# A change to a kernel

A Trainium2 kernel in Tile. Each change is traced through the code before it is run; then its result is given, and at the end why.

## The inputs

From the reference program:

~~~python
D_MODEL = 1024
BATCH = 1
SEQ = 256
DEPTH = 1
DEC_BATCH = 1
DEC_SEQ = 1024
PAST_LEN = 256
GRID_W = 64
MIX_WIDTH = D_MODEL
CONV_WIDTH = MIX_WIDTH // 2
SSD_WIDTH = MIX_WIDTH - CONV_WIDTH
SSD_HEAD_DIM = 64
SSD_HEADS = SSD_WIDTH // SSD_HEAD_DIM
SSD_GROUPS = 2
HEADS_PER_GROUP = SSD_HEADS // SSD_GROUPS
D_STATE = 128
CHUNK = 128
KSIZE = 3
D_FF = 2816
N_MOD = 6
EPS = 1e-6
SSD_CONV_CH = SSD_WIDTH + 2 * SSD_GROUPS * D_STATE
D_IN_PROJ = 3 * CONV_WIDTH + 2 * SSD_WIDTH + 2 * SSD_GROUPS * D_STATE + 2 * SSD_HEADS
kernel_name = "hybrid_shortconv_ssd_convffn_diffusion_step"
_drawn_inputs = setup_inputs
def setup_inputs(seed: int = 0) -> dict:
    key = jax.random.key(seed)
    ks = jax.random.split(key, 32)
    f32 = jnp.float32
    nrm = lambda k, shp, s: jax.random.normal(k, shp, f32) * s
    dt0 = jnp.exp(jax.random.uniform(ks[14], (DEPTH, 2, SSD_HEADS), f32, np.log(1e-3), np.log(1e-1)))
    return {
        "x_prompt": nrm(ks[0], (BATCH, SEQ, D_MODEL), 1.0),
        "x_sample": nrm(ks[1], (DEC_BATCH, DEC_SEQ, D_MODEL), 1.0),
        "state_ssd_fwd": nrm(ks[2], (DEC_BATCH, DEPTH, SSD_HEADS, SSD_HEAD_DIM, D_STATE), 0.5),
        "state_ssd_bwd": nrm(ks[3], (DEC_BATCH, DEPTH, SSD_HEADS, SSD_HEAD_DIM, D_STATE), 0.5),
        "c": nrm(ks[4], (DEC_BATCH, D_MODEL), 1.0),
        "c_ctx": nrm(ks[5], (D_MODEL,), 1.0),
        "g_norm1": 1.0 + nrm(ks[6], (DEPTH, D_MODEL), 0.02),
        "g_norm2": 1.0 + nrm(ks[7], (DEPTH, D_MODEL), 0.02),
        "w_ada": nrm(ks[8], (DEPTH, D_MODEL, N_MOD * D_MODEL), 0.5 * D_MODEL ** -0.5),
        "b_ada": nrm(ks[9], (DEPTH, N_MOD * D_MODEL), 0.02),
        "w_in": nrm(ks[10], (DEPTH, D_MODEL, D_IN_PROJ), D_MODEL ** -0.5),
        "w_conv_short": nrm(ks[11], (DEPTH, KSIZE, CONV_WIDTH), KSIZE ** -0.5),
        "w_conv_ssd": nrm(ks[12], (DEPTH, KSIZE, SSD_CONV_CH), KSIZE ** -0.5),
        "b_conv_ssd": nrm(ks[13], (DEPTH, SSD_CONV_CH), 0.02),
        "dt_bias": jnp.log(jnp.expm1(dt0)),
        "a_log": jnp.log(jax.random.uniform(ks[15], (DEPTH, 2, SSD_HEADS), f32, 1.0, 16.0)),
        "d_skip": 1.0 + nrm(ks[16], (DEPTH, SSD_HEADS), 0.1),
        "g_ssd_norm": 1.0 + nrm(ks[17], (DEPTH, SSD_WIDTH), 0.02),
        "w_out": nrm(ks[18], (DEPTH, MIX_WIDTH, D_MODEL), MIX_WIDTH ** -0.5),
        "w_up": nrm(ks[19], (DEPTH, D_MODEL, 2 * D_FF), D_MODEL ** -0.5),
        "w_ffn_conv": nrm(ks[20], (DEPTH, KSIZE, KSIZE, 2 * D_FF), KSIZE ** -1.0),
        "b_ffn_conv": nrm(ks[21], (DEPTH, 2 * D_FF), 0.02),
        "w_down": nrm(ks[22], (DEPTH, D_FF, D_MODEL), D_FF ** -0.5),
        "g_final": 1.0 + nrm(ks[23], (D_MODEL,), 0.02),
    }
def setup_inputs(seed=0):
    import zlib
    import numpy as np
    out = dict(_drawn_inputs(seed))
    spreads = {}
    factors = {'g_norm2': 8.0, 'd_skip': 3.871, 'g_ssd_norm': 8.0, 'b_ffn_conv': 8.0, 'g_final': 2.9}
    for name, (base, spread) in spreads.items():
        noise = np.random.default_rng([zlib.crc32(name.encode()), seed]).standard_normal(out[name].shape)
        drawn = base * np.exp(spread * noise) if base else spread * noise
        out[name] = __import__('jax').numpy.asarray(drawn.astype(out[name].dtype))
    for name, factor in factors.items():
        out[name] = (out[name] * factor).astype(out[name].dtype)
    return out
~~~

## The kernel

This version passes the check below. Parts that the changes do not touch are left out, as marked.

~~~python
import numpy as np
import concourse.bass as bass
import concourse.tile as tile
from concourse import mybir
F32 = mybir.dt.float32
F32R = mybir.dt.float32r
AF = mybir.ActivationFunctionType
ALU = mybir.AluOpType
PSUM = bass.MemoryType.PSUM
DRAM = bass.MemoryType.DRAM
P = 128
D = 1024
KT = D // P
TP, TS = 256, 1024
TT = TP + TS
L = 128
NH = 8
HD = 64
N_IN = 24
N_FF = 22
GW = 64
EPS = 1e-6
TA = TP + 7 * GW
TB = TT - TA
OA = TP + 6 * GW
OB = TT - OA
GROUPS = [4, 4, 4, 4, 3, 3]
N_LOOP = 2
N_BOUND = 4
_SM = [("g1", 8), ("g2", 8), ("gf", 8), ("wcs", 12), ("wcx", 24), ("bcx", 8), ("dsk", 4),
       ("gsd", 4), ("wff", 44 * 9), ("bff", 44), ("bada", 48), ("cc", 16)]
def _sm_offsets():
    out, o = {}, 0
    for n, w in _SM:
        out[n] = (o, o + w)
        o += w
    return out, o
SMO, SMW = _sm_offsets()
class Norm:
    pass
def body(nc, tc, A):
    cnt = [0]
    def T(pool, shape, tag, bufs, dt=F32):
# ... lines 44 to 49 stand in the diff
        g.__exit__(None, None, None)
    act = nc.scalar.activation
    V = nc.vector
    dma = nc.sync.dma_start
    def tt(out, a, b, op, eng=None):
        (eng or V).tensor_tensor(out=out, in0=a, in1=b, op=op)
    def stt(out, a, s, b, op0, op1):
        V.scalar_tensor_tensor(out=out, in0=a, scalar=s, in1=b, op0=op0, op1=op1)
    def ts(out, a, s1, s2, op0, op1):
        V.tensor_scalar(out=out, in0=a, scalar1=s1, scalar2=s2, op0=op0, op1=op1)
    g_dr, dr = open_pool("dr", space=DRAM)
    g_con, con = open_pool("con")
    g_wst, wst = open_pool("wst")
    sm = T(con, [P, SMW], "sm", 1)
    wff0, wff1 = SMO["wff"]
    dma(sm[:, wff1:], A["sm"][:, wff1:])
    dma(sm[:, 0:wff0], A["sm"][:, 0:wff0])
    def smv(n):
        a, b = SMO[n]
        return sm[:, a:b]
    cst = T(con, [P, 128 + 40], "cst", 1)
    dma(cst, A["cst"][:, : 128 + 40])
# ... lines 72 to 74 left out
    dma(rows, A["rows"])
    ones = T(con, [P, P], "ones", 1)
    V.memset(ones, 1.0)
    epsc = T(con, [P, 1], "epsc", 1)
    V.memset(epsc, EPS)
    arow = T(con, [40, 1], "arow", 1)
    act(arow, rows[:, 0:1], AF.Exp)
    ts(arow, arow, -1.0, None, ALU.mult, ALU.bypass)
    sc = T(con, [P, KT, 32], "sc", 1)
    V.memset(sc, 0.0)
    act(sc[:, :, 0:2], smv("cc").rearrange("p (k v) -> p k v", v=2), AF.Silu)
    mod = T(con, [P, 48, 2], "mod", 1)
# ... lines 87 to 93 stand in the diff
    def pacc():
        return T(ps, [P, 1024], "acc", 2)
    def pst():
        return T(ps, [P, 512], "yp", 1)
    def psa():
        return T(ps, [P, 512], "sa", 3)
    def wload(src, lo_eng, raw=None):
        if raw is None:
            raw = T(wst, [P, KT, P], "raw", 2)
        dma(raw, src)
        hi = T(wst, [P, KT, P], "whi", 3, F32R)
        act(hi, raw, AF.Copy)
# ... lines 106 to 120 stand in the diff
        pt = [psa(), psa()]
        for k in range(KT):
            w = wt()
            dma(w, A["w_ada"][k * P:(k + 1) * P, (cc - 2) * 1024:(cc - 1) * 1024])
            q = 32 * (k % 4)
            for i in range(2):
                nc.tensor.matmul(pt[i][q:q + 32, :], sc[:, k, :], w[:, i * 512:(i + 1) * 512],
                                 start=k < 4, stop=k >= 4, skip_group_check=True,
                                 tile_position=(0, q))
        for i in range(2):
            s = T(cv, [P, 1024], "cv", 4)
            act(s[:, 0:512], pt[i], AF.Copy)
            tp = psa()
            for b in range(4):
                nc.tensor.transpose(tp[:, b * P:(b + 1) * P], s[:, b * P:(b + 1) * P], ident)
            b0 = cc * 8 + i * 4
            V.tensor_reduce(out=mod[:, b0:b0 + 4, :],
                            in_=tp.rearrange("p (b g v) -> p b v g", b=4, g=4)[:, :, 0:2, :],
                            axis=mybir.AxisListType.X, op=ALU.add)
            tt(mod[:, b0:b0 + 4, :], mod[:, b0:b0 + 4, :],
               smv("bada")[:, b0:b0 + 4].unsqueeze(2).broadcast_to([P, 4, 2]), ALU.add)
    def make_aff(i, blk, g):
        stt(aff[:, i], mod[:, blk * 8:(blk + 1) * 8, :], 1.0,
            smv(g).unsqueeze(2).broadcast_to([P, KT, 2]), ALU.add, ALU.mult)
    def col(blk, k, v):
        return mod[:, blk * 8 + k, v:v + 1]
    def after(a, b):
        tc.add_manual_dep(a.ins, b.ins.name, mybir.DependencyInfo(
            mybir.DependencyClass.NoSync, mybir.DependencyReason.DATA), reason="table order")
    def lnexp_table(prev):
        t = nc.scalar.preload_act_table_set("natural_log_exp_and_others")
        after(t, prev)
        return t
    def rstd(out, acc_ap, n, psf, width, prev, behind=None):
        tab = lnexp_table(prev)
        for a in range(0, n, 512):
            b = min(n, a + 512)
            pp = psf()
            mm = nc.tensor.matmul(pp[:, 0:b - a], ones, acc_ap[:, a:b], start=True, stop=True)
            if behind is not None:
                after(mm, behind)
            ln = act(out[:, a:b], pp[:, 0:b - a], AF.Ln, scale=1.0 / width, bias=epsc)
            after(ln, tab)
        return act(out, out, AF.Exp, scale=-0.5)
    xT = A["xT"]
    xp = [T(cv, [P, 4, TP], "xl", 2) for _ in range(2)]
# ... lines 167 to 177 left out
    xs = [T(nrm, [P, TS], "x", 8) for _ in range(KT)]
    pr_s = [psa(), psa()]
    for k in range(KT):
        dma(xs[k], xT[:, k, TP:TT])
        q = T(cv, [P, TS], "cv", 4)
        sq = act(q, xs[k], AF.Square)
# ... lines 184 to 186 left out
        if k < 6:
            tt(q, q, qe, ALU.add)
        for i in range(2):
            nc.tensor.matmul(pr_s[i], ones, q[:, i * 512:(i + 1) * 512], start=k == 1, stop=k == KT - 1)
    tab = lnexp_table(sq)
    rp = T(cv, [P, TP], "cv", 4)
    rs = T(cv, [P, TS], "cv", 4)
    for r, a, b, src in ((rp, 0, TP, pr_p[:, 0:TP]), (rs, 0, 512, pr_s[0]), (rs, 512, TS, pr_s[1])):
        after(act(r[:, a:b], src, AF.Ln, scale=1.0 / D, bias=epsc), tab)
        act(r[:, a:b], r[:, a:b], AF.Exp, scale=-0.5)
    for q in range(2):
        tt(xp[q], xp[q], rp.unsqueeze(1).broadcast_to([P, 4, TP]), ALU.mult)
    wdt = T(sd, [P, 640], "toks", 1)[:, 0:KT * 32].rearrange("p (k r) -> p k r", r=32)
    dma(wdt, A["w_dt"])
    hp_hi = [T(sd, [P, 4, TP], "bc", 4, F32R) for _ in range(2)]
    hp_lo = [T(sd, [P, 4, TP], "bc", 4, F32R) for _ in range(2)]
    hs_hi, hs_lo = [], []
# ... lines 204 to 216 stand in the diff
        tp = pst()
        for b in range(2):
            nc.tensor.transpose(tp[:, b * P:(b + 1) * P], s[:, b * P:(b + 1) * P], ident)
        V.tensor_reduce(out=modv[:, 0:2, k],
                        in_=tp[:, 0:2 * P].rearrange("p (b g v) -> p b v g", b=2, g=4)[:, :, 0:2, :],
                        axis=mybir.AxisListType.X, op=ALU.add)
        tt(modv[:, 0:2, k], modv[:, 0:2, k], badav[:, 0:2, k].unsqueeze(2).broadcast_to([P, 2, 2]),
           ALU.add)
        ts(aff[:, 0, k], modv[:, 1, k], 1.0, smv("g1")[:, k:k + 1], ALU.add, ALU.mult)
    def dtmm(pd, ks, h, n):
        for k in ks:
# ... lines 228 to 234 left out
    pd_s = [psa(), psa()]
    ada_block(0)
    for k in range(KT):
        raw = T(wst, [P, N_LOOP, P], "raw", 2)
        dma(raw, A["w_l"][k])
        wh = T(wst, [P, N_LOOP, P], "whi", 3, F32R)
        act(wh, raw, AF.Copy)
        wl = T(wst, [P, N_LOOP, P], "wlo", 3, F32R)
# ... lines 243 to 247 left out
        hi = T(hsp, [P, TS], "h", 16, F32R)
        act(hi, x, AF.Identity, scale=aff[:, 0, k, 1:2], bias=col(0, k, 1))
        ts(x, x, aff[:, 0, k, 1:2], col(0, k, 1), ALU.mult, ALU.add)
        lo = T(hsp, [P, TS], "h", 16, F32R)
# ... lines 252 to 254 left out
        if k == 0:
            pps = [[pp[:, 0:512], pp[:, 512:1024]] for pp in (pacc(), pacc())]
        for t, pp in enumerate(pps):
            for n, (wt, ht) in enumerate(((wh, hi), (wh, lo), (wl, hi))):
                for i in range(2):
                    nc.tensor.matmul(pp[i], wt[:, t, :], ht[:, i * 512:(i + 1) * 512],
                                     start=k == 0 and n == 0, stop=k == KT - 1 and n == 2)
        q, i = k // 4, k % 4
        act(hp_hi[q][:, i], xp[q][:, i], AF.Identity, scale=aff[:, 0, k, 0:1], bias=col(0, k, 0))
        ts(xp[q][:, i], xp[q][:, i], aff[:, 0, k, 0:1], col(0, k, 0), ALU.mult, ALU.add)
        if i == 3:
            dtmm(pd_s, range(k - 3, k + 1), lambda k: xs[k], TS)
            tt(hp_lo[q], xp[q], hp_hi[q].bitcast(F32), ALU.subtract, nc.gpsimd)
    class S:
        pass
    sets = []
    for name, t0, n, v in (("p", 0, TP, 0), ("s", TP, TS, 1)):
        s = S()
        s.name, s.t0, s.T, s.v, s.nc, s.n = name, t0, n, v, n // L, 0
        s.chunks = [(a, min(a + 512, n)) for a in range(0, n, 512)]
        s.csd = T(dr, [2, 2, 4, n], f"csd{name}", 1)
        s.sbd = T(dr, [s.nc, P, 512], f"sbd{name}", 1)
# ... lines 277 to 282 stand in the diff
        s.n += 1
        wh, wl = wload(A["w_in"][m], lo_eng, T(nrm, [P, KT, P], "x", 8) if s.name == "p" else None)
        pp = psa() if s.name == "p" and s.n <= 2 else pacc()
        outs = []
        for a, b in s.chunks:
            outs.append((pp[:, a:b], (lambda k, a=a, b=b: s.hi(k)[:, a:b]),
                         (lambda k, a=a, b=b: s.lo(k)[:, a:b])))
        ends = mm3(outs, wh, wl, KT)
        mid_mm[0] = ends[KT // 2 - 1]
        last_mm.append(ends[-1])
        return pp[:, 0:s.T]
    def conv1d_sb(out, u, w, n):
        stt(out[:, 1:n], u[:, 0:n - 1], w[0], out[:, 1:n], ALU.mult, ALU.add)
        stt(out[:, 0:n - 1], u[:, 1:n], w[2], out[:, 0:n - 1], ALU.mult, ALU.add)
    def xbc(s, i, out, lo_eng):
        w = [smv("wcx")[:, i * 3 + t:i * 3 + t + 1] for t in range(3)]
        b = smv("bcx")[:, i:i + 1]
        if s.name == "s" and i < N_LOOP:
            u = pps[i]
            for c in range(2):
                act(out[:, c * 512:(c + 1) * 512], u[c], AF.Identity, scale=w[1], bias=b)
            stt(out[:, 1:513], u[0], w[0], out[:, 1:513], ALU.mult, ALU.add)
            stt(out[:, 513:TS], u[1][:, 0:511], w[0], out[:, 513:TS], ALU.mult, ALU.add)
            stt(out[:, 0:511], u[0][:, 1:512], w[2], out[:, 0:511], ALU.mult, ALU.add)
            stt(out[:, 511:TS - 1], u[1], w[2], out[:, 511:TS - 1], ALU.mult, ALU.add)
        else:
            pp = proj(s, 16 + i, lo_eng)
            act(out, pp, AF.Identity, scale=w[1], bias=b)
            conv1d_sb(out, pp, w, s.T)
        if s.name == "s":
            act(out, out, AF.Silu)
# ... lines 314 to 321 stand in the diff
        p1 = proj(s, j, lo_eng)
        u = T(cv, [P, n], "cv", 4)
        act(u, p1, AF.Copy)
        yield
        p2 = proj(s, 8 + j, lo_eng)
        tt(u, p2, u, ALU.mult)
        v = T(cv, [P, n], "cv", 4)
        act(v, u, AF.Copy, scale=w[1])
        conv1d_sb(v, u, w, n)
        yield
        p3 = proj(s, 4 + j, lo_eng)
        tt(v, p3, v, ALU.mult)
        hi = T(cv, [P, n], "xl", 2, F32R)
        act(hi, v, AF.Copy)
        lo = T(cv, [P, n], "xl", 2, F32R)
        tt(lo, v, hi.bitcast(F32), ALU.subtract)
        dma(oad[j, 0, :, s.t0:s.t0 + n], hi.bitcast(F32))
        dma(oad[j, 1, :, s.t0:s.t0 + n], lo.bitcast(F32))
        yield
    def dtcopy(s, pd):
        d4 = T(wst, [P, s.T], "raw", 2) if s.name == "s" else T(cv, [P, s.T], "cv", 4)
# ... lines 343 to 345 left out
    def dtstage(s, d4, behind):
        n = s.T
        v = T(cv, [40, n], "cv", 4)
        for a, b in s.chunks:
            p2 = psa()
            mm = nc.tensor.matmul(p2[0:40, 0:b - a], sel, d4[:, a:b], start=True, stop=True)
# ... lines 352 to 354 left out
        tab = lnexp_table(vi)
# ... lines 356 to 364 left out
        act(w, lw, AF.Exp, scale=-1.0)
# ... lines 366 to 393 left out
    def dttok(s, v, e2, ce):
        s.tok = T(sd, [P, s.nc, 2, 40], f"tok{s.name}", 1)
        for c0 in range(0, s.nc, 4):
            cn = min(4, s.nc - c0)
            tp = psa()
            for c in range(cn):
                for i, src in enumerate((v, e2)):
                    o = (c * 2 + i) * 40
                    mm = nc.tensor.transpose(tp[:, o:o + 40], src[:, (c0 + c) * L:(c0 + c + 1) * L],
                                             ident[0:40, 0:40])
                    if c0 == c == i == 0:
                        after(mm, last_mm[-1])
            act(s.tok[:, c0:c0 + cn].rearrange("p c i r -> p (c i r)"), tp[:, 0:cn * 80], AF.Copy)
        dg = T(cv, [40, 8, 40], "cv", 4)
        for i in range(s.nc):
            V.tensor_scalar(out=dg[:, i, :], in0=ident[0:40, 0:40], scalar1=ce[:, i:i + 1],
                            scalar2=None, op0=ALU.mult)
        pdx = psa()
        nc.tensor.matmul(pdx[:, 0:s.nc * 40], ones[0:40, :],
                         dg[:, 0:s.nc].rearrange("p c r -> p (c r)"), start=True, stop=True)
        s.dec = T(sd, [P, s.nc, 40], f"dec{s.name}", 1)
        act(s.dec.rearrange("p c r -> p (c r)"), pdx[:, 0:s.nc * 40], AF.Exp)
    sw = [None]
    def tok_major(s, c, want_raw, r0):
        cl = slice(c * L, (c + 1) * L)
        xt = psa()
        for j in range(4):
            nc.tensor.transpose(xt[:, j * P:(j + 1) * P], s.X[j][:, cl], ident)
        bt = psa()
        for g in range(2):
# ... lines 424 to 435 stand in the diff
        ad = psa()
        for g in range(2):
            nc.tensor.matmul(ad[:, g * 256:(g + 1) * 256], btok[:, g, :],
                             xd[:, g * 256:(g + 1) * 256], start=True, stop=True)
        new = T(sw[0], [P, 512], tag, 3 if tag == "sb" else 3)
        if st is None:
            act(new, ad, AF.Copy)
        else:
            tt(new.rearrange("p (h q) -> p h q", q=HD), st.rearrange("p (h q) -> p h q", q=HD),
               s.dec[:, c, r0:r0 + 8].unsqueeze(2).broadcast_to([P, NH, HD]), ALU.mult)
            tt(new, ad, new, ALU.add)
        return new
    def ssd_pass1(s):
        st = [None]
        def step(c):
            if st[0] is not None:
                dma(s.sbd[c], st[0])
            if c > 0 or s.name == "p":
                btok, xd, _ = tok_major(s, c, False, 32)
                st[0] = state_step(s, c, st[0], btok, xd, 32, "sb")
            if c == 0 and s.name == "p":
                dma(A["o_stb"], st[0])
        if s.name == "s":
            st[0] = T(sw[0], [P, 512], "sb", 3)
            dma(st[0], A["st"][:, 1])
        return [lambda c=c: step(c) for c in range(s.nc - 1, -1, -1)]
    def ssd_pass2(s, fill):
# ... lines 463 to 466 left out
        def front(c):
            cl = slice(c * L, (c + 1) * L)
# ... lines 469 to 483 left out
        def prep(u, g):
# ... lines 485 to 490 left out
            for a in range(2):
                for h in range(4):
                    r = 32 * a + 4 * g + h
                    act(wm[:, a * 4 + h, :], wm[:, a * 4 + h, :], AF.Exp,
                        bias=s.tok[:, u.c, 0, r:r + 1])
# ... lines 496 to 501 left out
        def output(u, g, behind):
            wm, csb = u.wm[g]
            if g == 0:
                u.yp = T(ps, [P, 4, L], "yp", 1)
            for hh in range(4):
                h = 4 * g + hh
                o = u.yp[64 * (h % 2):64 * (h % 2) + 64, h // 2, :]
                mms = [(u.xtok, wm[:, hh, :])]
                if u.sf is not None:
                    mms.append((u.sf, csb[:, hh, :]))
                if u.sb is not None:
                    mms.append((u.sb, csb[:, 4 + hh, :]))
                for i, (lt, rr) in enumerate(mms):
                    mm = nc.tensor.matmul(o, lt[:, h * HD:(h + 1) * HD], rr, start=i == 0,
                                          stop=i == len(mms) - 1, tile_position=(0, 64 * (h % 2)))
                    if behind is not None and hh == i == 0:
                        after(mm, behind)
            for j in range(2 * g, 2 * g + 2):
                stt(s.X[j][:, u.cl], s.X[j][:, u.cl], smv("dsk")[:, j:j + 1], u.yp[:, j, :],
                    ALU.mult, ALU.add)
        u = front(0)
        us = [(u, 0), (u, 1)]
# ... lines 524 to 530 stand in the diff
                us.append((u, i % 2))
                prep(*us[-1])
        if s.name == "p":
            dma(A["o_stf"], sf[0])
    PV, PG = nc.vector, nc.gpsimd
    SP.hi = lambda k: hp_hi[k // 4][:, k % 4]
    SP.lo = lambda k: hp_lo[k // 4][:, k % 4]
    xall = T(xy, [P, 4, TP], "xp", 1)
    bcall = T(sd, [P, 4, TP], "bcp", 1)
    SP.X = [xall[:, i] for i in range(4)]
    bcp = [bcall[:, i] for i in range(4)]
# ... lines 542 to 548 stand in the diff
    for i in range(8):
        xbc(SP, i, (SP.X + bcp)[i], PG if i % 3 else PV)
        if i == 5:
            pd_p = [psa()]
            dtmm(pd_p, range(KT), lambda k: xp[k // 4][:, k % 4], TP)
# ... lines 554 to 559 stand in the diff
            dts = dtstage(SP, d4_p, silu)
    for j in range(4):
        for _ in outa(SP, j, PG):
# ... lines 563 to 581 stand in the diff
        for j in range(4):
            zproj(SS, j, PG)
            yield
# ... lines 585 to 678 stand in the diff
            if k == 0:
                st.acc = T(nt, [P, TA], "nacc", 1)[:, 0:n]
                act(st.acc, x, AF.Square)
            else:
                q = T(nt, [P, TA], "nq", 2)[:, 0:n]
                st.sq = act(q, x, AF.Square)
                tt(st.acc, st.acc, q, ALU.add)
        def fin():
            st.r = T(nt, [P, TA], "nr", 1)[:, 0:n]
            rstd(st.r, st.acc, n, pdn, D, st.sq)
        return [lambda k=k: step(k) for k in range(KT)] + [fin]
    def norm2_steps(t0, n, parts, alloc, done):
        st = Norm()
        def step(k):
            t = T(nt, [P, TA], "nq", 2)[:, 0:n]
            tt(t, x1[k][:, t0:t0 + n], st.r, ALU.mult)
            hi, lo = alloc(k, 0), alloc(k, 1)
            for c, a, b, v in parts:
                act(hi[:, a:b], t[:, a:b], AF.Identity, scale=aff[:, 1, k, v:v + 1], bias=col(3, k, v))
                ts(t[:, a:b], t[:, a:b], aff[:, 1, k, v:v + 1], col(3, k, v), ALU.mult, ALU.add)
# ... lines 699 to 713 stand in the diff
    def norm2_b_steps():
        def alloc(k, i):
            return T(nt, [P, TB], "nh", 2, F32R)
        def done(k, hi, lo):
            dma(h2d[k, 0], hi.bitcast(F32))
            dma(h2d[k, 1], lo.bitcast(F32))
        return norm2_steps(TA, TB, [(0, 0, TB, 1)], alloc, done)
    def up(blk, m, h2s):
        wh, wl = wload(A["w_up"][m], PG)
        pp = pacc2()
        parts = PARTS_A if blk == 0 else PARTS_B
        outs = []
        for c, a, b, v in parts:
            outs.append((pp[:, c:c + b - a], (lambda k, a=a, b=b: h2s[k][0][:, a:b]),
                         (lambda k, a=a, b=b: h2s[k][1][:, a:b])))
        mm3(outs, wh, wl, KT)
        w = [smv("wff")[:, m * 9 + t:m * 9 + t + 1] for t in range(9)]
        bias = smv("bff")[:, m:m + 1]
        cc = T(ff, [P, 768], "cc", 4)
        def tap(o, u, t):
            stt(o, u, w[t], o, ALU.mult, ALU.add)
# ... lines 735 to 767 left out
    NO = OA
    assert OA == OB == 640
    def up_pair(blk, gi, j, h2s, between):
# ... lines 771 to 776 left out
        if gi % 2 == 0:
            hi, lo = [T(yb, [P, NO], "yb", 8, F32R) for _ in range(2)]
        else:
            hi, lo = [T(ff, [P, NO], "g2", 8, F32R) for _ in range(2)]
# ... lines 781 to 784 left out
    def down(blk, gi, gs, ms):
        nj = GROUPS[gi]
        j0 = sum(GROUPS[:gi])
        t0 = 0 if blk == 0 else OA
        for m in ms:
# ... lines 790 to 792 left out
            wh = T(ff, [P, 4, P], "dhi", 2, F32R)[:, 0:nj]
            act(wh, raw, AF.Copy)
            wl = T(ff, [P, 4, P], "dlo", 2, F32R)[:, 0:nj]
            tt(wl, raw, wh.bitcast(F32), ALU.subtract, PG)
            for a, b, v in DPARTS[blk]:
                o = pdn()[:, 0:b - a]
                mm3([(o, (lambda k: gs[k][0][:, a:b]), (lambda k: gs[k][1][:, a:b]))], wh, wl, nj)
                xx = x1[m][:, t0 + a:t0 + b]
                stt(xx, o, col(5, m, v), xx, ALU.mult, ALU.add)
    def final_steps(t0, n):
        st = Norm()
        def step(k):
            t = T(nt, [P, TA], "nq", 2)[:, 0:n]
            stt(t, x1[k][:, t0:t0 + n], smv("gf")[:, k:k + 1], st.r, ALU.mult, ALU.mult)
            dma(A["o_y"][k, :, t0:t0 + n], t)
        return stat_steps(t0, n, st) + [lambda k=k: step(k) for k in range(KT)]
    def down_last(gi, gs):
        nj = GROUPS[gi]
        j0 = sum(GROUPS[:gi])
        assert 2 * nj <= KT
        ws = []
        for m in range(0, KT, 2):
            raw = T(wst, [P, KT, P], "raw", 2)
            for i in range(2):
                off = (j0 * KT + (m + i) * nj) * P * P
                dma(raw[:, i * nj:(i + 1) * nj],
                    A["w_down"][off:off + nj * P * P].rearrange("(p j c) -> p j c", p=P, j=nj))
            if m < 6:
                wh = T(wst, [P, KT, P], "whi", 3, F32R)
                wl = T(wst, [P, KT, P], "wlo", 3, F32R)
                act(wh[:, 0:2 * nj], raw[:, 0:2 * nj], AF.Copy)
                tt(wl[:, 0:2 * nj], raw[:, 0:2 * nj], wh[:, 0:2 * nj].bitcast(F32), ALU.subtract, PG)
                ws += [(wh[:, i * nj:(i + 1) * nj], wl[:, i * nj:(i + 1) * nj]) for i in range(2)]
# ... lines 826 to 834 stand in the diff
            last = b == NO
            t0, n = OA + a, b - a
            qs, us = [], {}
            for m in range(KT):
                pp = pacc2()[:, 0:n]
# ... lines 840 to 849 stand in the diff
                else:
                    tt(qs[0], qs[0], q, ALU.add)
            tab = None if last else lnexp_table(sq)
            pr = pdn()[:, 0:n]
            for i, q in enumerate(qs):
                nc.tensor.matmul(pr, ones, q, start=i == 0, stop=i == len(qs) - 1)
            r = T(nt, [P, TA], "nr", 1)[:, 0:n]
            ln = act(r, pr, AF.Ln, scale=1.0 / D, bias=epsc)
            if tab is not None:
                after(ln, tab)
            act(r, r, AF.Exp, scale=-0.5)
            for k in range(KT):
                if k in us:
                    t = us[k]
                    tt(t, t, r, ALU.mult, PG)
                else:
                    t = T(yb, [P, NO], "yb", 8)[:, 0:n]
                    stt(t, x1[k][:, t0:t0 + n], smv("gf")[:, k:k + 1], r, ALU.mult, ALU.mult)
                (nc.scalar if last and k % 2 else nc.sync).dma_start(A["o_y"][k, :, t0:t0 + n], t)
    prev = None
    for blk in range(2):
        steps = norm2_b_steps() if blk == 0 else final_steps(0, OA)
        if blk == 0:
            hh = [h2[k] for k in range(KT)]
# ... lines 874 to 881 stand in the diff
        for gi, nj in enumerate(GROUPS):
            cur, j0 = [], sum(GROUPS[:gi])
            late = 4 if blk == 1 and gi == len(GROUPS) - 1 else 1
            left = list(range(0 if gi else N_BOUND, KT))
            def some(slot):
                if prev is not None:
                    todo = KT if gi else KT - N_BOUND
                    n = -((late - todo) * max(slot - 1, 0) // (2 * nj - 1))
                    if slot == 2 * nj:
                        n = todo
                    ms = [left.pop(0) for _ in range(n - (todo - len(left)))]
                    down(*((blk, gi - 1) if gi else (0, len(GROUPS) - 1)), prev, ms)
            for i in range(nj):
                cur.append(up_pair(blk, gi, j0 + i, hh, lambda: some(2 * i + 1)))
                some(2 * i + 2)
                if gi >= 1 and steps:
                    steps.pop(0)()
            prev = cur
        assert not steps
        if blk == 0:
# ... lines 902 to 908 stand in the diff
    a = {k: np.ascontiguousarray(np.asarray(v)) for k, v in inp.items()}
    f = np.float32
    def chan(v):
        return v.reshape(-1, P).T
    x = np.concatenate([a["x_prompt"][0], a["x_sample"][0]], axis=0)
    out = {"xT": x.T.reshape(KT, P, TT).transpose(1, 0, 2)}
    w_in = a["w_in"][0]
    out["w_in"] = w_in[:, :N_IN * P].reshape(KT, P, N_IN, P).transpose(2, 1, 0, 3)
    w_dt = np.zeros((P, KT, 32), f)
# ... lines 918 to 920 left out
    out["w_ad1"] = w_ada[:, :2 * D].reshape(2, 4, P, 2, KT, P).transpose(4, 0, 2, 1, 3, 5)
    out["w_ada"] = w_ada[:, 2 * D:]
    out["w_l"] = w_in[:, 16 * P:(16 + N_LOOP) * P].reshape(KT, P, N_LOOP, P)
    out["w_out"] = np.roll(a["w_out"][0].reshape(KT, P, KT, P), -4, axis=0).transpose(2, 1, 0, 3)
# ... lines 925 to 927 left out
    for nj in GROUPS:
        blocks.append(wd[j0:j0 + nj].transpose(2, 1, 0, 3).reshape(-1))
        j0 += nj
    out["w_down"] = np.concatenate(blocks)
    sm = {
# ... lines 933 to 963 left out
def kernel(**inputs):
# ... lines 965 to 968 left out
    arrays, A = {}, {}
    for n, v in lay.items():
        arrays[f"in_{n}"] = v
        A[n] = nc.dram_tensor(f"in_{n}", v.shape, mybir.dt.from_np(v.dtype), kind="ExternalInput").ap()
    for n, shape in _OUT:
        A[n] = nc.dram_tensor(f"out_{n}", shape, F32, kind="ExternalOutput").ap()
# ... lines 975 to 981 left out
~~~

## The check

Each version is built for the chip and then run in the instruction-level simulator with its race detector on. The run must end, and the outputs must be finite and agree with the reference within bounds. A version can fail by a data race, a semaphore race, a deadlock, NaN or inf, wrong values, a read of memory that it has not written, or a refusal by the build. The simulator fills memory that was never written with NaN and refuses most reads of bytes that still belong to an earlier tile. Tile gives a tile its slot at its first write; tiles of one tag take their slots in the order in which the code first writes them, while other ready work may be reordered; a deadlock over slots is found when the kernel is built.

## Change 1, to the kernel above

~~~diff
--- before.py
+++ after.py
@@ -44,6 +44,8 @@
         cnt[0] += 1
         return pool.tile(list(shape), dt, tag=tag, bufs=bufs, name=f"{tag}_{cnt[0]}")
     def open_pool(name, side="left", **kw):
+        if "space" not in kw:
+            kw["reuse_waits"] = "tile"
         g = tc.tile_pool(name=name, bufs=1, side=side, **kw)
         return g, g.__enter__()
     def close_pool(g):
@@ -87,7 +89,7 @@
     aff = T(con, [P, 2, KT, 2], "aff", 1)
     g_hs, hsp = open_pool("hsp", side="right")
     g_cv, cv = open_pool("cv", side="right")
-    g_xy, xy = open_pool("xy", side="right")
+    g_xy, xy = open_pool("xy")
     g_sd, sd = open_pool("sd")
     g_nrm, nrm = open_pool("nrm")
     g_ps, ps = open_pool("ps1", space=PSUM)
@@ -106,15 +108,16 @@
         lo = T(wst, [P, KT, P], "wlo", 3, F32R)
         tt(lo, raw, hi.bitcast(F32), ALU.subtract, lo_eng)
         return hi, lo
-    def mm3(outs, wh, wl, n):
+    def mm3(outs, wh, wl, ks):
         mms = []
-        for k in range(n):
+        ks = list(range(ks)) if isinstance(ks, int) else ks
+        for k in ks:
             for o, rh, rl in outs:
-                nc.tensor.matmul(o, wh[:, k, :], rh(k), start=k == 0, stop=False)
+                nc.tensor.matmul(o, wh[:, k, :], rh(k), start=k == ks[0], stop=False)
             for o, rh, rl in outs:
                 nc.tensor.matmul(o, wh[:, k, :], rl(k), start=False, stop=False)
             for o, rh, rl in outs:
-                mm = nc.tensor.matmul(o, wl[:, k, :], rh(k), start=False, stop=k == n - 1)
+                mm = nc.tensor.matmul(o, wl[:, k, :], rh(k), start=False, stop=k == ks[-1])
             mms.append(mm)
         return mms
     def ada(cc, wt):
@@ -204,13 +207,13 @@
     modv = mod.rearrange("p (b k) v -> p b k v", k=KT)
     badav = smv("bada").rearrange("p (b k) -> p b k", k=KT)
     def ada_block(k):
-        wa = [T(xy, [P, 4, 2 * P], "xs", 4) for _ in range(2)]
+        wa = T(xy, [P, 2, 4, 2 * P], "xs", 2)
         for i in range(2):
-            dma(wa[i], A["w_ad1"][k, i])
+            dma(wa[:, i], A["w_ad1"][k, i])
         pm = psa()
         for j in range(KT):
             q = 32 * (j % 4)
-            nc.tensor.matmul(pm[q:q + 32, 0:2 * P], sc[:, j, :], wa[j // 4][:, j % 4, :],
+            nc.tensor.matmul(pm[q:q + 32, 0:2 * P], sc[:, j, :], wa[:, j // 4, j % 4, :],
                              start=j < 4, stop=j >= 4, skip_group_check=True, tile_position=(0, q))
         s = T(cv, [P, 2 * P], "cv", 4)
         act(s, pm[:, 0:2 * P], AF.Copy)
@@ -277,6 +280,7 @@
         sets.append(s)
     SP, SS = sets
     oad = T(dr, [4, 2, P, TT], "oad", 1)
+    yd = T(dr, [4, 2, P, TT], "yd", 1)
     zd = T(dr, [4, P, TT], "zd", 1)
     last_mm, mid_mm = [], [None]
     def proj(s, m, lo_eng):
@@ -314,8 +318,8 @@
     def zproj(s, j, lo_eng):
         pp = proj(s, 12 + j, lo_eng)
         z = T(cv, [P, s.T], "xl", 2)
-        act(z, pp, AF.Copy)
-        nc.scalar.dma_start(zd[j, :, s.t0:s.t0 + s.T], z)
+        s.zact = act(z, pp, AF.Silu)
+        dma(zd[j, :, s.t0:s.t0 + s.T], z)
     def outa(s, j, lo_eng):
         n = s.T
         w = [smv("wcs")[:, j * 3 + t:j * 3 + t + 1] for t in range(3)]
@@ -424,12 +428,12 @@
             nc.tensor.transpose(bt[:, g * P:(g + 1) * P], s.B[g][:, cl], ident)
         btok = T(sw[0], [P, 2, P], "btok", 2)
         act(btok.rearrange("p g n -> p (g n)"), bt[:, 0:256], AF.Copy)
-        xd = T(sw[0], [P, 512], "xd", 4)
+        xd = T(sw[0], [P, 512], "xd", 3)
         tt(xd.rearrange("p (h q) -> p h q", q=HD), xt.rearrange("p (h q) -> p h q", q=HD),
            s.tok[:, c, 1, r0:r0 + 8].unsqueeze(2).broadcast_to([P, NH, HD]), ALU.mult)
         xtok = None
         if want_raw:
-            xtok = T(sw[0], [P, 512], "xd", 4)
+            xtok = T(sw[0], [P, 512], "xd", 3)
             act(xtok, xt, AF.Copy)
         return btok, xd, xtok
     def state_step(s, c, st, btok, xd, r0, tag):
@@ -524,7 +528,7 @@
         for g in range(2):
             prep(u, g)
         for i in range(2 * s.nc):
-            output(*us[i], fill(s, i))
+            output(*us[i], fill(i))
             if i + 2 < 2 * s.nc:
                 if i % 2 == 0:
                     u = front(i // 2 + 1)
@@ -542,7 +546,8 @@
     SP.B, SP.C = bcp[0:2], bcp[2:4]
     SS.hi = lambda k: hs_hi[k]
     SS.lo = lambda k: hs_lo[k]
-    SS.X = [T(xy, [P, TS], "xs", 4) for _ in range(4)]
+    xpair = [T(xy, [P, 2, TS], "xs", 2) for _ in range(2)]
+    SS.X = [xpair[i // 2][:, i % 2] for i in range(4)]
     d4_s = dtcopy(SS, pd_s)
     for i in range(N_LOOP):
         xbc(SS, i, SS.X[i], PG)
@@ -554,6 +559,8 @@
             d4_p = dtcopy(SP, pd_p)
     act(xall, xall, AF.Silu)
     silu = act(bcall, bcall, AF.Silu)
+    def ada_s(cc):
+        ada(cc, lambda: T(nrm, [P, 1024], "x", 8))
     for j in range(4):
         zproj(SP, j, PG if j % 2 else PV)
         if j == 0:
@@ -563,19 +570,21 @@
             pass
         if j == 0:
             dttok(SP, *dts)
-    dts = dtstage(SS, d4_s, silu)
+    dts = dtstage(SS, d4_s, SP.zact)
     bcs = [T(sd, [P, TS], "bc", 4) for _ in range(4)]
     SS.B, SS.C = bcs[0:2], bcs[2:4]
+    ADA = {2: 2, 3: 3, 5: 4, 6: 5}
     for i in range(N_LOOP, 8):
         xbc(SS, i, (SS.X + bcs)[i], PV)
         if i == 4:
             dttok(SS, *dts)
-        if i >= 4:
-            ada(i - 2, lambda: T(nrm, [P, 1024], "x", 8))
+        if i in ADA:
+            ada_s(ADA[i])
     make_aff(1, 4, "g2")
     close_pool(g_nrm)
     g_sw, sw[0] = open_pool("sw")
-    mask = sm[:, wff0:wff0 + 2 * L].rearrange("p (a l) -> p a l", a=2)
+    dma(sm[:, wff0:wff1], A["sm"][:, wff0:wff1])
+    mask = T(sw[0], [P, 2, L], "mask", 1)
     dma(mask, A["cst"][:, 168:168 + 256].rearrange("p (a l) -> p a l", a=2))
     SP.mask = SS.mask = mask
     def fillers():
@@ -585,94 +594,145 @@
         for j in range(4):
             yield from outa(SS, j, PG)
     filler = fillers()
-    def fill(s, i):
-        if i % 2 == 0 if s.name == "p" else i % 3 != 2:
-            next(filler, None)
-            return mid_mm[0]
-        return last_mm[-1]
-    for step in ssd_pass1(SS) + ssd_pass1(SP):
+    def project():
+        next(filler, None)
+        return mid_mm[0]
+    def split_wout(m, eng):
+        return wload(A["w_out"][m], eng)
+    def gate_p():
+        z = T(cv, [P, 4, TP], "cv", 4)
+        dma(z, zd[:, :, 0:TP].rearrange("j p t -> p j t"))
+        tt(xall, xall, z, ALU.mult)
+        sq = act(z, xall, AF.Square)
+        tt(z[:, 0:2], z[:, 0:2], z[:, 2:4], ALU.add)
+        tab = lnexp_table(sq)
+        pp = psa()
+        for i in range(2):
+            mm = nc.tensor.matmul(pp[:, 0:TP], ones, z[:, i], start=i == 0, stop=i == 1)
+            if i == 0:
+                after(mm, last_mm[-1])
+        r = T(cv, [P, TP], "cv", 4)
+        after(act(r, pp[:, 0:TP], AF.Ln, scale=1.0 / 512, bias=epsc), tab)
+        act(r, r, AF.Exp, scale=-0.5)
+        for j in range(4):
+            stt(xall[:, j], xall[:, j], smv("gsd")[:, j:j + 1], r, ALU.mult, ALU.mult)
+        hi = T(cv, [P, 4, TP], "xl", 2, F32R)
+        act(hi, xall, AF.Copy)
+        lo = T(cv, [P, 4, TP], "xl", 2, F32R)
+        tt(lo, xall, hi.bitcast(F32), ALU.subtract)
+        for i, src in enumerate((hi, lo)):
+            dma(yd[:, i, :, 0:TP].rearrange("j p t -> p j t"), src.bitcast(F32))
+    def gate_chunk(c, hr):
+        cl = slice(c * L, (c + 1) * L)
+        tl = slice(TP + c * L, TP + (c + 1) * L)
+        zu = T(xy, [P, 8, L], "xp", 1, F32R)
+        z, u = zu[:, 0:4].bitcast(F32), zu[:, 4:8]
+        uf = u.bitcast(F32)
+        dma(z, zd[:, :, tl].rearrange("j p t -> p j t"))
+        for q in range(2):
+            tt(uf[:, 2 * q:2 * q + 2], xpair[q][:, :, cl], z[:, 2 * q:2 * q + 2], ALU.mult)
+        act(z, uf, AF.Square)
+        tt(z[:, 0:2], z[:, 0:2], z[:, 2:4], ALU.add)
+        pp = psa()
+        for i in range(2):
+            mm = nc.tensor.matmul(pp[:, 0:L], ones, z[:, i], start=i == 0, stop=i == 1)
+            if i == 0:
+                after(mm, last_mm[-1])
+        hi, r = hr[:, 0:4], hr[:, 4].bitcast(F32)
+        act(r, pp[:, 0:L], AF.Ln, scale=1.0 / 512, bias=epsc)
+        act(r, r, AF.Exp, scale=-0.5)
+        for j in range(4):
+            stt(uf[:, j], uf[:, j], smv("gsd")[:, j:j + 1], r, ALU.mult, ALU.mult)
+        act(hi, uf, AF.Copy)
+        tt(u, uf, hi.bitcast(F32), ALU.subtract)
+        for i, src in enumerate((hi, u)):
+            dma(yd[:, i, :, tl].rearrange("j p t -> p j t"), src.bitcast(F32))
+    PARTS_A = [(0, 0, TP, 0), (512, TP, TA, 1)]
+    PARTS_B = [(256, 0, 256, 1), (512, 256, TB, 1)]
+    KS_A = [4, 5, 6, 0, 1, 2, 3, 7]
+    KS_B = [4, 5, 6, 7, 0, 1, 2, 3]
+    ph = Norm()
+    def mix_load(pool, tag, bufs, w, k, t0, n):
+        src = oad[k - 4] if k >= 4 else yd[k]
+        out = []
+        for i in range(2):
+            t = T(pool, [P, w], tag, bufs, F32R)
+            dma(t[:, 0:n].bitcast(F32), src[i, :, t0:t0 + n])
+            out.append(t)
+        return out
+    def open_mix():
+        close_pool(g_cv)
+        close_pool(g_hs)
+        ph.g_ma, ph.ma = open_pool("ma", side="right")
+        ph.g_x1, ph.x1p = open_pool("x1", side="right")
+        ph.g_gt, ph.gt = open_pool("gt", side="right")
+        ph.mix = {k: mix_load(ph.ma, "ya", 16, TA, k, 0, TA) for k in KS_A}
+        ph.x1 = [T(ph.x1p, [P, TT], "x1", 8) for _ in range(KT)]
+        for k in range(KT):
+            dma(ph.x1[k], xT[:, k, :])
+    def wout_steps(mix, parts, t0, ks, alloc, eng, cuts):
+        x1 = ph.x1
+        for m in range(KT):
+            wh, wl = split_wout(m, eng)
+            pp = alloc()
+            for c in range(0, KT, cuts):
+                for k in ks[c:c + cuts]:
+                    st, sp = k == ks[0], k == ks[-1]
+                    for w, i, first, last in ((wh, 0, st, False), (wh, 1, False, False), (wl, 0, False, sp)):
+                        for p0, a, b, v in parts:
+                            mm = nc.tensor.matmul(pp[:, p0:p0 + b - a], w[:, k, :], mix[k][i][:, a:b],
+                                                  start=first, stop=last)
+                last_mm.append(mm)
+                if c + cuts >= KT:
+                    for p0, a, b, v in parts:
+                        xx = x1[m][:, t0 + a:t0 + b]
+                        stt(xx, pp[:, p0:p0 + b - a], col(2, m, v), xx, ALU.mult, ALU.add)
+                yield
+    N_PROJ = 8
+    N_FILL = 3
+    def fill_s(i):
+        if i == 0:
+            gate_p()
+        elif i % 2 == 0:
+            hr = T(cv, [P, 8, L], "cv", 4, F32R) if i <= N_PROJ else T(ph.gt, [P, 5, L], "hr", 1, F32R)
+            gate_chunk(i // 2 - 1, hr)
+        if i < N_PROJ:
+            project()
+            behind = mid_mm[0]
+        else:
+            if i == N_PROJ:
+                open_mix()
+                ph.steps = wout_steps(ph.mix, PARTS_A, 0, KS_A, pacc, PG, 2)
+            for _ in range(N_FILL):
+                next(ph.steps, None)
+            behind = last_mm[-1]
+        return behind
+    scans = ssd_pass1(SP) + ssd_pass1(SS)
+    for i, step in enumerate(scans):
         step()
-    ssd_pass2(SP, fill)
-    ssd_pass2(SS, fill)
-    for _ in filler:
+        if i in (1, 3, 5, 7):
+            project()
+    ssd_pass2(SP, lambda i: project())
+    ssd_pass2(SS, fill_s)
+    gate_chunk(7, T(ph.gt, [P, 5, L], "hr", 1, F32R))
+    for _ in ph.steps:
         pass
     close_pool(g_sw)
     close_pool(g_sd)
-    g_ya, ya = open_pool("ya")
-    g_yb, yb = open_pool("yb")
-    g_gt, gt_ = open_pool("gt")
-    mya = [[T(ya, [P, TA], "ya", 8, F32R) for _ in range(2)] for _ in range(4)]
-    myb = [[T(yb, [P, OB], "yb", 8, F32R) for _ in range(2)] for _ in range(4)]
-    def gate(s, behind):
-        n = s.T
-        acc = T(gt_, [P, n], "gq", 3)
-        for j in range(4):
-            z = T(gt_, [P, n], "gz", 2)
-            dma(z, zd[j, :, s.t0:s.t0 + n])
-            act(z, z, AF.Silu)
-            tt(s.X[j], s.X[j], z, ALU.mult)
-            if j == 0:
-                act(acc, s.X[j], AF.Square)
-            else:
-                q = T(gt_, [P, n], "gq", 3)
-                sq = act(q, s.X[j], AF.Square)
-                tt(acc, acc, q, ALU.add)
-        r = T(gt_, [P, n], "gq", 3)
-        rstd(r, acc, n, pst, 512, sq, behind)
-        for j in range(4):
-            y = s.X[j]
-            stt(y, y, smv("gsd")[:, j:j + 1], r, ALU.mult, ALU.mult)
-            parts = [(0, n, mya, s.t0)] if s.name == "p" else \
-                [(0, TA - TP, mya, TP), (TA - TP, TS, myb, 0)]
-            for a, b, dst, o in parts:
-                hi = dst[j][0][:, o:o + b - a]
-                act(hi, y[:, a:b], AF.Copy)
-                tt(dst[j][1][:, o:o + b - a], y[:, a:b], hi.bitcast(F32), ALU.subtract)
-    with tc.high_priority():
-        gate(SP, last_mm[-5])
-        gate(SS, last_mm[-3])
     close_pool(g_xy)
-    close_pool(g_gt)
-    close_pool(g_cv)
-    close_pool(g_hs)
+    close_pool(ph.g_gt)
     close_pool(g_ps)
     g_ps, ps = open_pool("ps2", space=PSUM)
-    g_oa, oa = open_pool("oa")
-    g_x1, x1p = open_pool("x1")
+    g_yb, yb = open_pool("yb")
     g_nt, nt = open_pool("nt")
     g_ob, ob = open_pool("ob", side="right")
-    moa = [[T(oa, [P, TA], "oa", 8, F32R) for _ in range(2)] for _ in range(4)]
-    for j in range(4):
-        for i in range(2):
-            dma(moa[j][i].bitcast(F32), oad[j, i, :, 0:TA])
-    x1 = [T(x1p, [P, TT], "x1", 8) for _ in range(KT)]
-    for k in range(KT):
-        dma(x1[k], xT[:, k, :])
-    mob = [[T(ob, [P, TB], "ob", 8, F32R) for _ in range(2)] for _ in range(4)]
-    for j in range(4):
-        for i in range(2):
-            dma(mob[j][i].bitcast(F32), oad[j, i, :, TA:TT])
+    x1 = ph.x1
+    mixb = {k: mix_load(ob, "ob", 8, TB, k, TA, TB) if k >= 4 else
+            mix_load(yb, "yb", 8, OB, k, TA, TB) for k in KS_B}
     def pacc2():
         return T(ps, [P, 1024], "acc", 3)
     def pdn():
         return T(ps, [P, 512], "dn", 2)
-    mixa = mya + moa
-    mixb = myb + mob
-    PARTS_A = [(0, 0, TP, 0), (512, TP, TA, 1)]
-    PARTS_B = [(256, 0, 256, 1), (512, 256, TB, 1)]
-    def wout(src, parts, t0):
-        for m in range(KT):
-            wh, wl = wload(A["w_out"][m], PV)
-            pp = pacc2()
-            outs = []
-            for c, a, b, v in parts:
-                outs.append((pp[:, c:c + b - a],
-                             (lambda k, a=a, b=b: src[k][0][:, a:b]),
-                             (lambda k, a=a, b=b: src[k][1][:, a:b])))
-            mm3(outs, wh, wl, KT)
-            for c, a, b, v in parts:
-                xx = x1[m][:, t0 + a:t0 + b]
-                stt(xx, pp[:, c:c + b - a], col(2, m, v), xx, ALU.mult, ALU.add)
     def stat_steps(t0, n, st):
         def step(k):
             x = x1[k][:, t0:t0 + n]
@@ -699,15 +759,14 @@
             tt(lo, t, hi.bitcast(F32), ALU.subtract)
             done(k, hi, lo)
         return stat_steps(t0, n, st) + [lambda k=k: step(k) for k in range(KT)]
-    wout(mixa, PARTS_A, 0)
     h2 = {}
     def alloc_a(k, i):
-        return T(ya, [P, TA], "ya", 8, F32R) if k < 4 else T(oa, [P, TA], "oa", 8, F32R)
+        return T(ph.ma, [P, TA], "ya", 16, F32R)
     for f in norm2_steps(0, TA, PARTS_A, alloc_a, lambda k, hi, lo: h2.__setitem__(k, (hi, lo))):
         f()
-    wout(mixb, PARTS_B, TA)
+    for _ in wout_steps(mixb, PARTS_B, TA, KS_B, pacc2, PV, KT):
+        pass
     close_pool(g_ob)
-    dma(sm[:, wff0:wff1], A["sm"][:, wff0:wff1])
     g_ff, ff = open_pool("ff")
     h2d = T(dr, [KT, 2, P, TB], "h2d", 1)
     ptd = T(dr, [2 * N_FF, P, 2 * GW], "ptd", 1)
@@ -826,9 +885,9 @@
             else:
                 for i in range(2):
                     r = raw[:, i * nj:(i + 1) * nj]
-                    wh = T(ya, [P, nj, P], "ya", 8, F32R)
+                    wh = T(ph.ma, [P, nj, P], "ya", 16, F32R)
                     act(wh, r, AF.Copy)
-                    wl = T(oa, [P, nj, P], "oa", 8, F32R)
+                    wl = T(ph.ma, [P, nj, P], "ya", 16, F32R)
                     tt(wl, r, wh.bitcast(F32), ALU.subtract, PG)
                     ws.append((wh, wl))
         for a, b in ((0, 384), (384, NO)):
@@ -840,10 +899,10 @@
                 mm3([(pp, (lambda k: gs[k][0][:, a:b]), (lambda k: gs[k][1][:, a:b]))], *ws[m], nj)
                 xx = x1[m][:, t0:t0 + n]
                 stt(xx, pp, col(5, m, 1), xx, ALU.mult, ALU.add)
-                q = T(oa, [P, TA], "oa", 8)[:, 0:n]
+                q = T(ph.ma, [P, TA], "ya", 16)[:, 0:n]
                 sq = act(q, xx, AF.Square)
                 if not last or m in (2, 6):
-                    us[m] = T(ya, [P, TA], "ya", 8)[:, 0:n] if last else T(yb, [P, NO], "yb", 8)[:, 0:n]
+                    us[m] = T(ph.ma, [P, TA], "ya", 16)[:, 0:n] if last else T(yb, [P, NO], "yb", 8)[:, 0:n]
                     act(us[m], xx, AF.Copy, scale=smv("gf")[:, m:m + 1])
                 if m == 0 or m >= 6:
                     qs.append(q)
@@ -874,8 +933,7 @@
         else:
             hh = []
             for k in range(KT):
-                pr = [T(ya, [P, TA], "ya", 8, F32R) if k < 4 else T(oa, [P, TA], "oa", 8, F32R)
-                      for _ in range(2)]
+                pr = [T(ph.ma, [P, TA], "ya", 16, F32R) for _ in range(2)]
                 for i in range(2):
                     dma(pr[i][:, 0:TB].bitcast(F32), h2d[k, i])
                 hh.append(pr)
@@ -902,7 +960,7 @@
             down(blk, len(GROUPS) - 1, prev, range(N_BOUND))
         else:
             down_last(len(GROUPS) - 1, prev)
-    for g in (g_ff, g_nt, g_x1, g_oa, g_yb, g_ya, g_wst, g_con, g_ps, g_dr):
+    for g in (g_ff, g_nt, g_yb, ph.g_x1, ph.g_ma, g_wst, g_con, g_ps, g_dr):
         close_pool(g)
 _OUT = [("o_y", (KT, P, TT)), ("o_stf", (P, 512)), ("o_stb", (P, 512))]
 def _layout(inp):
~~~

### Trace

1. Diff in order.
- `open_pool` passes `reuse_waits="tile"` to non-DRAM pools.
- `xy` moves to the left stack, between `wst` and `sd`.
- `mm3` takes an int or a list of k.
- `ada_block` fills one `[P,2,4,256]` tile, tag `xs`, bufs 2. `SS.X` becomes views of two `[P,2,TS]` tiles.
- New DRAM tile `yd`.
- `zproj` stores Silu(z) and its DMA goes to sync.
- `xd` bufs drop 4 to 3.
- `fill` loses `s`.
- `ada` moves to i = 2,3,5,6. `dtstage(SS)` gets `SP.zact`.
- `mask` gets a tile in `sw`, and the `wff` load comes early.
- `gate` becomes `gate_p` plus `gate_chunk`. `open_mix` closes `cv` and `hsp` inside pass 2. `wout_steps` interleaves w_out.
- `ya`/`oa` merge into `ph.ma`, tag `ya`, bufs 16.

2. Pool stacks. Left: con, wst, xy, sd, nrm; nrm closes, sw opens; later sw, sd, xy close. Right: hs, cv; `open_mix` closes cv then hs and opens ma, x1, gt; gt closes, ob opens and closes. At the end ff, nt, yb (left) and x1, ma (right) close before wst and con. Each close hits the top of its own side.

3. Does the region freed at `open_mix` hold the new pools? Printed: hsp 16*4096 = 65536, cv (4+2)*4096 = 24576, together 90112 B. New: ma 16*2816 = 45056, x1 8*5120 = 40960, gt 5*128*4 = 2560, together 88576 B. It fits, 1536 B spare. `xs` holds 2*8192, the same as 4*4096. `sw` changes by -2048 + 1024. The tail is the same sum: ya+oa was 16*2816, yb 20480.

4. Is every projection finished before `close_pool(g_cv)` and `close_pool(g_hs)`? The filler yields 4 (zproj SS) + 4*3 (outa) = 16. Calls: scans 4 (i = 1,3,5,7 of 10), SP pass 2*2 = 4, SS i = 0..7 is 8: 16. The sixteenth, at i = 7, runs through `dma(oad[j, 1, ...])` for j = 3. At i = 8 `open_mix` reads a fully written `oad` and no projection remains.

5. Gate timing. `output(*us[i], fill(i))` evaluates `fill(i)` first. At i = 2, outputs 0 and 1 are issued, so chunk 0 is complete, and `gate_chunk(0)` reads it. At i = 8, `gate_chunk(3)` runs with `hr` in `cv` (i <= 8) before `open_mix`. At i = 14, chunk 6; chunk 7 after the pass. Mix A reads `yd` tokens 0..703: prompt 256 plus sample 0..447, inside chunks 0..3. Mix B reads 704..1279, after chunk 7. Thus no `yd` byte is read unwritten.

6. Values. Old: silu(z)*X, mean square over 512, times gsd and r, split hi/lo. New `zd` already holds Silu; neither gate reapplies it. Squares of four groups are folded to two, and the two accumulating matmuls with `ones` complete the sum, `scale=1.0/512`. `hi` takes `uf`; `tt(u, uf, hi.bitcast(F32))` is an exact in-place elementwise write. `z` and `u` are disjoint halves of `zu`. w_out rolled by -4 wants ssd at k 0..3, conv at 4..7: `oad[k - 4] if k >= 4 else yd[k]` agrees.

7. Slots in `cv` (4). `gate_p` needs z and r; the filler holds `u` of outa 1 after eight calls, so three. Later gates need one `hr` beside at most u and v. `xl`: hi and lo, none held across a yield.
Could `ada` at i = 2,3, now before `dttok(SS)`, exhaust `cv`? What `dtstage` leaves live is partly left out, but `outa(SP, 0)` runs between the prompt's `dtstage` and `dttok` and needs u and v together, so at most two results stay live; `ada` needs one `s` at a time. Room remains. Its PSUM demand is pt, pt, tp: three `sa`, as before.

8. `sb` (3). `ssd_pass1(SS)` writes its initial state first while the list is built, then SP's A and B: three live at once. The first SS product needs a fourth tile while the initial one is still read. A is free after B and its DMA, B after `dma(A["o_stb"], ...)`; slots come from a free pool, so it takes A's. No cycle.

9. `xd` (3). front(c+1) runs while `xtok` of c is held for output(2c+1): xtok_c, xd_{c+1}, xtok_{c+1} are three. That needs xd_c consumed in front(c), lines left out. No printed line says otherwise, since `output` uses only `u.xtok`.

10. `xp` (1). `xall` is last read by the lo subtraction in `gate_p`; nothing names `SP.X` later. Each `zu` ends with its `yd` DMA before the next begins. `gt`'s `hr` behaves alike.

11. PSUM. `wout_steps` calls `pacc` (2 tiles of 2 banks) only from i = 8, when projections stopped, one pp at a time. PARTS_A uses columns 0..255 and 512..959, one group per bank; start occurs for each part only on (wh, 0) at k = 4, stop at k = 7 with wl. Part B uses 256..511 and 512..831. Interleaved scan groups occupy other tiles, hence other banks. `wh`/`wl` live across three yields with three buffers. Steps: 32 yields, 24 in i = 8..15, remainder drained before the pools close.

12. Edges. Every `after(...)` points at an earlier instruction: `SP.zact` set in the earlier `zproj` loop, `last_mm[-1]`, `mid_mm[0]`. Cross-engine data ordering stays with the tile dependencies, `yd` and `zd` being tracked DRAM tiles. Sync DMAs of `yd` then mix loads are a write followed by a read; the Trainium skill's DMA page says the same queue does not order them, and the tracked dependency supplies the completion wait.

13. `mask` is written by DMA before its first read; `wff` is loaded well before `up`. `mod` blocks 2..5 come from ADA values 2,3,4,5 before `make_aff(1, 4)`. GpSimd gets only SBUF operands; psum readers are ACT and DVE, and each DVE instruction has one PSUM input.

14. Late `ya` use: 16 mix tiles are released after w_out A, then 16 h2 tiles; in `down_last` at most a few of wh/wl, q and us are live, each no larger than 2816 B.

15. Unseen: whether lines 469-501 draw on `cv` or `hsp` after i = 8, and how `reuse_waits` behaves. The printed scan tiles come from `sw[0]`. Riskiest new access is the mix A load at i = 8 over memory of `cv`/`hsp` and from `yd`; it is closed by `gate_chunk(i // 2 - 1, hr)` preceding `open_mix()` and by the exhausted filler. The forecast is a pass.

Verdict before the run: it passes the check (chance of passing: 77 in 100).

### Result

The version passed the check.

## Why change 1 passed

A near version produced NaN or inf:

~~~text
NonfiniteError: yd_121_572 has 8192 nan elements, 9.090909090909092%
~~~

From that version to this one:

~~~diff
--- before.py
+++ after.py
@@ -692,4 +692,9 @@
     N_FILL = 3
     def fill_s(i):
+        if i == 0:
+            gate_p()
+        elif i % 2 == 0:
+            hr = T(cv, [P, 8, L], "cv", 4, F32R) if i <= N_PROJ else T(ph.gt, [P, 5, L], "hr", 1, F32R)
+            gate_chunk(i // 2 - 1, hr)
         if i < N_PROJ:
             project()
@@ -697,6 +702,4 @@
         else:
             if i == N_PROJ:
-                for _ in filler:
-                    pass
                 open_mix()
                 ph.steps = wout_steps(ph.mix, PARTS_A, 0, KS_A, pacc, PG, 2)
@@ -704,9 +707,4 @@
                 next(ph.steps, None)
             behind = last_mm[-1]
-        if i == 0:
-            gate_p()
-        elif i % 2 == 0:
-            hr = T(cv, [P, 8, L], "cv", 4, F32R) if i < N_PROJ else T(ph.gt, [P, 5, L], "hr", 1, F32R)
-            gate_chunk(i // 2 - 1, hr)
         return behind
     scans = ssd_pass1(SP) + ssd_pass1(SS)
~~~

The weakest place is the mix A load. At i = 8 `open_mix()` reads `yd` tokens 0..703, that is 256 prompt tokens and sample tokens 0..447. Sample 384..447 belongs to chunk 3, so `gate_chunk(3)` must be traced before the load. Here `fill_s` runs `gate_chunk(i // 2 - 1, hr)` first, and the tracked dependency on the DRAM tile then makes the load wait for that store.

The near version called `open_mix()` first and gated afterwards. When the load was traced, chunk 3 had no store, so no dependency could order it after one. The message fits exactly: 64 missing tokens × 128 partitions = 8192 elements, and 8192 of 704 × 128 = 90112 is 9.0909%. The rule is code order: a tile read traced before its write sees what was there before, and the message shows that as NaN.

Moving the gate forward also needs `i <= N_PROJ`. At i = 8 `ph.gt` is not yet open and `cv` still is, so `hr` must come from `cv`.

The removed `for _ in filler` drain protected nothing. The 4 + 4 + 8 = 16 calls already reach the last of 16 yields, after both final `oad` stores.

The trace in hindsight. Step 5 decided it: chunk 3 is gated "before `open_mix`" at i = 8, and mix A needs sample tokens up to 447. Step 4's sixteen calls and step 3's 90112 against 88576 bytes recount correctly. Step 1 is wrong on one point: the test is `"space" not in kw`, so `reuse_waits="tile"` goes only to the pools opened without a `space`, and the PSUM pools do not get it either. Steps 7 (what `dtstage` keeps live), 9 (whether `xd` is consumed in `front`) and 15 (what `front` and `prep` draw, and `reuse_waits`) rested on left-out lines or unseen builder behaviour; the pass settles these for the build and simulator, while a chip run is not shown.

To carry over. When a consumer's load is moved into the loop that produces its DRAM input, compute the highest index the load covers and confirm that the chunk holding it is stored earlier in code order, including a chunk only partly covered.
